# A change to a kernel

A Trainium2 kernel in raw Bass. Each change is traced through the code before it is run; then its result is given, and at the end why.

## The inputs

From the reference program:

~~~python
D_MODEL = 1024
BATCH = 1
SEQ = 512
DEPTH = 1
GRID_W = 64
CTX_LEN = 256
D_MIX = D_MODEL
HEAD_DIM = 64
RW_W = D_MIX // 4
RW_H = RW_W // HEAD_DIM
RW_DH = HEAD_DIM
RW_LW = 64
RW_LA = 64
RW_LG = 128
NA_W = D_MIX // 2
NA_H = NA_W // HEAD_DIM
NA_KR = 8
NA_KC = 16
SC_W = D_MIX - RW_W - NA_W
SC_K = 3
PEER_H = 8
PEER_NKEYS = 128
PEER_N = PEER_NKEYS * PEER_NKEYS
PEER_DQ = 256
PEER_TOPK = 16
PEER_CHUNK = 128
NORM_EPS = 1e-6
GN_EPS = 64e-5
NEG_INF = -1e30
IN_SPLITS = (RW_W, RW_W, RW_W, 2 * RW_LW, 2 * RW_LA, RW_LG, NA_W, NA_W, NA_W, SC_W, SC_W, SC_W)
D_IN = sum(IN_SPLITS)
DEPTH_2 = 2
MEM_LEN = 256
ROPE_THETA = 10000.0
BLOCK = 128
SWA_HEADS = 8
SWA_KV_HEADS = 2
SWA_WINDOW = 128
MLA_HEADS = 8
MLA_Q_RANK = 384
MLA_KV_RANK = 256
MLA_NOPE_DIM = 64
MLA_ROPE_DIM = 32
MLA_V_DIM = 64
A_Q = SWA_HEADS * HEAD_DIM
A_KV = SWA_KV_HEADS * HEAD_DIM
EVEN_IN = A_Q + 2 * A_KV + MLA_Q_RANK + MLA_KV_RANK + MLA_ROPE_DIM
DIL_HEADS = D_MODEL // HEAD_DIM
X_HEADS = 4
def setup_inputs(seed=0):
    out = dict(first_inputs(seed))
    for name, value in second_inputs(seed + 1).items():
        if name != "x":
            out[name + "_2"] = value
    return out
def setup_inputs(seed=0):
    import zlib
    import numpy as np
    out = dict(_drawn_inputs(seed))
    spreads = {}
    factors = {'norm1_g': 6.08,
     'norm2_g': 8.0,
     'rw_w_up': 8.0,
     'rw_a0': 8.0,
     'rw_a_up': 2.726,
     'rw_k_k': 8.0,
     'rw_k_a': 8.0,
     'rw_lnx_g': 8.0,
     'na_rpb': 8.0,
     'l0_mix_norm_2': 8.0,
     'l0_sinks_2': 8.0,
     'l0_q_norm_2': 8.0,
     'l0_kv_norm_2': 8.0,
     'l0_x_norm_2': 8.0,
     'l0_mem_norm_2': 8.0,
     'l0_ffn_norm_2': 6.38,
     'l1_mix_norm_2': 8.0,
     'l1_x_norm_2': 8.0,
     'l1_mem_norm_2': 8.0,
     'l1_ffn_norm_2': 19.692,
     'final_norm_2': 7.886}
    for name, (base, spread) in spreads.items():
        noise = np.random.default_rng([zlib.crc32(name.encode()), seed]).standard_normal(out[name].shape)
        drawn = base * np.exp(spread * noise) if base else spread * noise
        out[name] = jnp.asarray(drawn.astype(out[name].dtype))
    for name, factor in factors.items():
        out[name] = (out[name] * factor).astype(out[name].dtype)
    return out
~~~

## The kernel

This version passes the check below. Parts that the changes do not touch are left out, as marked.

~~~python
from contextlib import ExitStack
import numpy as np
import concourse.bass as bass
from concourse import mybir
F32 = mybir.dt.float32
U32 = mybir.dt.uint32
I32 = mybir.dt.int32
ACT = mybir.ActivationFunctionType
ALU = mybir.AluOpType
AX = mybir.AxisListType.X
P = 128
D = 1024
# ... lines 13 to 24 left out
    def up(self, key):
        self.value += self.step
        assert self.at.setdefault(key, self.value) == self.value, key
        return self.sem, self.step
# ... lines 29 to 36 left out
    def wait_ge(self, signal, key):
        if not self.counting:
            v = signal.at[key]
            if self.met.get(signal, 0) < v:
                self.met[signal] = v
                self.e.wait_ge(signal.sem, v)
    def up(self, signal, key=None):
        self.steps += 1
        self.latest = signal, (self.steps if key is None else key)
        return signal.up(self.latest[1])
# ... lines 47 to 49 left out
    def claim(self, place, signal, key):
        if place in self.over:
            self.wait_ge(*self.over[place])
        self.over[place] = signal, key
# ... lines 54 to 76 left out
def constants():
# ... lines 78 to 109 left out
    c0 = np.clip(ci - 8, 0, 48)
# ... lines 111 to 129 left out
class Signals:
    def __init__(self, nc, ctx):
        self.nc, self.ctx, self.made = nc, ctx, {}
    def get(self, name, step):
        if name not in self.made:
            self.made[name] = Signal(self.ctx.enter_context(self.nc.semaphore(name)), step)
# ... lines 136 to 140 left out
    def counted(self):
        for s in self.made.values():
            s.value = 0
    def forget(self):
        for s in self.made.values():
# ... lines 146 to 148 left out
def memory(k, A, PS):
    C = k.C
    k.bank = [PS[:, 512 * b:512 * b + 512] for b in range(8)]
# ... lines 152 to 155 left out
    for name in ("ident", "ones", "headones", "flip", "rot64", "rot96", "cols"):
        k.K[name] = A.take(C[name].shape[1])
# ... lines 158 to 196 left out
    a.S = [A.take(width) for _ in range(2)]
# ... lines 198 to 238 left out
    S, na = k.S, k.na
# ... lines 240 to 245 left out
def prelude_sp(k, p):
    S, I, na = k.S, k.I, k.na
# ... lines 248 to 253 left out
    for n, (dst, src) in enumerate(k.rows_of):
# ... lines 255 to 276 left out
def prelude_pe(k, p):
    S = k.S
# ... lines 279 to 288 left out
    for j, (tag, sq, n) in enumerate((("lat", k.sq_x, T), ("ctx", k.sq_ctx, TC))):
# ... lines 290 to 315 left out
def prelude_act(k, p):
    S = k.S
# ... lines 318 to 322 left out
    for j, name in enumerate(("c", "c_ctx")):
# ... lines 324 to 331 left out
    for j, (tag, r, n) in enumerate((("lat", k.rstd, T), ("ctx", k.rstd_ctx, TC))):
# ... lines 333 to 338 left out
    for j, (tag, x) in enumerate((("lat", k.HT), ("ctx", k.HC))):
# ... lines 340 to 343 left out
def prelude_dve(k, p):
    S, na = k.S, k.na
# ... lines 346 to 367 left out
    for j, (tag, x) in enumerate((("lat", k.HT), ("ctx", k.HC))):
# ... lines 369 to 373 left out
    S, na = k.S, k.na
# ... lines 375 to 380 left out
    S = k.S
# ... lines 382 to 396 left out
    S = k.S
# ... lines 398 to 400 left out
        ins = p.e.matmul(k.bank[7][:, 2 * f:2 * f + 2], k.ada_sum[:, f // 4, f % 4 * P:f % 4 * P + P], k.ones[:, 0:2], start=True,
                         stop=True, skip_group_check=True)
    ins.then_inc(*p.up(S.ada_turned, 1))
def ada_rest_dve(k, p):
    S = k.S
# ... lines 406 to 413 left out
        ins = p.e.matmul(k.bank[b][0:m, 0:n], k.W[slot][:, c, 0:m], rhs(c), start=c == 0, stop=c == c_n - 1,
                         skip_group_check=True)
    ins.then_inc(*p.up(k.S.proj_filled, key))
def load_w(k, p, slot, pieces, key):
    p.claim(("w", slot), k.S.proj_filled, key)
    for j, (c0, w, n, src) in enumerate(pieces):
        p.e.dma_start(k.W[slot][:, 0:n, c0:c0 + w], src).then_inc(
            *p.up(k.S.landed(f"w{slot}"), key if j == len(pieces) - 1 else (key, j)))
class Work:
    def __init__(self, steps):
        self.steps, self.has_qk = steps, steps is None
    def advance(self, n):
        for _ in range(n):
            if self.steps is not None and next(self.steps, None) == "qk":
                self.has_qk = True
    def to_qk(self):
        while not self.has_qk:
            self.advance(1)
def attention_order(a):
    n = len(a.units(0))
    yield "scores", 0
    yield "values", 0
# ... lines 436 to 446 stand in the diff
            if a.ends_tile(u - 1):
                ended.append(u - 1)
        for x in waiting:
            yield "store", x
    yield "rest", 0
    for x in ended:
        yield "store", x
    yield "output", n - 1
    yield "store", n - 1
def before(a, i, u, back):
    n = len(a.units(0))
    j = i * n + u - back
    return None if j < 0 else (a.name, j // n, j % n)
# ... lines 460 to 465 stand in the diff
    barrier(k, p, a.name + "<")
    for i in range(a.n):
        work = Work(a.prep_pe(k, p, a, i + 1) if i + 1 < a.n else None)
        units = a.units(i)
        for step, u in attention_order(a):
            key = a.name, i, u
            if step == "project":
                work.advance(u)
                continue
            if step == "rest":
                run(work.steps)
                continue
            if step == "next":
                work.to_qk()
                continue
            if step == "values":
                a.values_pe(k, p, a, i)
                continue
# ... lines 484 to 502 stand in the diff
                for b in group:
                    p.claim(("bank", b), (S.act_weights, S.dve_weights)[u % 2], key)
                s = a.S[u % 2]
                for j in range(m // P):
                    ins = p.e.transpose(k.PS[:, group[0] * 512 + j * P:group[0] * 512 + j * P + P], s[:, j * P:j * P + P],
                                        k.ident)
                ins.then_inc(*p.up(S.weights_filled, key))
            elif step == "output":
                p.wait_ge((S.act_weights, S.dve_weights)[u % 2], key)
                p.wait_ge(S.values_ready, a.values_at(i))
                p.claim(("bank", a.out), S.output_scaled, key)
                pt = a.PT[u % 2]
# ... lines 515 to 518 left out
            elif step == "store":
                p.wait_ge(S.output_scaled, key)
                p.claim(("bank", a.store), (S.act_stored, S.dve_stored)[tile % 2], key)
                p.e.transpose(k.bank[a.store][:, 0:P], a.O[tile], k.ident).then_inc(*p.up(S.store_filled, key))
    barrier(k, p, a.name + ">")
def attention_act(k, p, a):
    S = k.S
    run(a.prep_act(k, p, a, 0))
    barrier(k, p, a.name + "<")
    for i in range(a.n):
        work = Work(a.prep_act(k, p, a, i + 1) if i + 1 < a.n else None)
        units = a.units(i)
        for step, u in attention_order(a):
            key = a.name, i, u
            if step == "project":
                work.advance(u)
                continue
            if step == "rest":
                run(work.steps)
                continue
            if step == "next":
                work.to_qk()
                continue
            if step == "values":
                a.values_act(k, p, a, i)
                continue
            tile, c0, w, qa, ka, va, bias, sink = units[u]
            m, nb = ka.shape[1], 0 if bias is None else bias.shape[1]
            if step == "scores":
                group, s, cols = a.scores[u % len(a.scores)], a.S[u % 2], a.small[:, u % 4, :]
# ... lines 549 to 552 left out
                p.wait_ge(S.scores_low, key)
                if nb:
                    last = nb == m and sink is None
                    p.e.activation(s[:, 0:nb], s[:, 0:nb], ACT.Exp, bias=low, scale=-1.0, accum_out=cols[:, 2:3]).then_inc(
                        *(p.up(S.weights_exp, key) if last else p.up(S.scalar_step)))
                if nb < m:
                    c = 3 if nb else 2
                    p.e.activation(s[:, nb:m], k.PS[:, group[0] * 512 + nb:group[0] * 512 + m], ACT.Exp, bias=low, scale=-1.0,
                                   accum_out=cols[:, c:c + 1]).then_inc(*p.up(S.weights_exp, key))
                if sink is not None:
                    p.e.activation(cols[:, 3:4], sink, ACT.Exp, bias=low, scale=-1.0).then_inc(*p.up(S.weights_exp, key))
            elif step == "weights" and u % 2 == 0:
                group = a.weights[u % len(a.weights)]
# ... lines 566 to 569 left out
                p.e.activation(a.PT[0][:, 0:m], k.PS[:, group[0] * 512:group[0] * 512 + m],
                               ACT.Copy).then_inc(*p.up(S.act_weights, key))
            elif step == "store" and tile % 2 == 0:
# ... lines 573 to 575 left out
def attention_dve(k, p, a):
    S = k.S
# ... lines 578 to 580 left out
    for i in range(a.n):
        work = Work(a.prep_dve(k, p, a, i + 1) if i + 1 < a.n else None)
        units = a.units(i)
        for step, u in attention_order(a):
            key = a.name, i, u
            if step == "project":
                work.advance(u)
                continue
            if step == "rest":
                run(work.steps)
                continue
            if step == "next":
                work.to_qk()
                if i + 1 < a.n:
                    p.wait_ge(S.scores_filled, key)
                    a.finish_dve(k, p, a, i + 1)
                continue
            if step == "values":
                continue
            tile, c0, w, qa, ka, va, bias, sink = units[u]
            m, nb = ka.shape[1], 0 if bias is None else bias.shape[1]
            cols = a.small[:, u % 4, :]
            low = cols[:, 0:1]
            if step == "scores":
                group, s = a.scores[u % len(a.scores)], a.S[u % 2]
                ps = k.PS[:, group[0] * 512:group[0] * 512 + m]
# ... lines 607 to 610 left out
                p.wait_ge(S.scores_filled, key)
                if nb:
                    last = nb == m and sink is None
                    p.e.tensor_tensor_reduce(out=s[:, 0:nb], in0=ps[:, 0:nb], in1=bias, scale=1.0, scalar=FAR, op0=ALU.add,
                                             op1=ALU.min, accum_out=low).then_inc(
                                                 *p.up(S.scores_low if last else S.scores_biased, key))
                if nb < m:
                    c = 1 if nb else 0
                    p.e.tensor_reduce(cols[:, c:c + 1], ps[:, nb:m], AX, ALU.min).then_inc(
                        *(p.up(S.vector_step) if nb else p.up(S.scores_low, key)))
                    if nb:
                        p.in_order()
                        p.e.tensor_tensor(low, low, cols[:, 1:2], ALU.min).then_inc(*p.up(S.scores_low, key))
                if sink is not None:
                    p.in_order()
                    p.e.tensor_tensor(low, low, sink, ALU.min).then_inc(*p.up(S.scores_low, key))
            elif step == "weights" and u % 2 == 1:
                group = a.weights[u % len(a.weights)]
# ... lines 629 to 632 left out
                p.e.tensor_copy(a.PT[1][:, 0:m],
                                k.PS[:, group[0] * 512:group[0] * 512 + m]).then_inc(*p.up(S.dve_weights, key))
            elif step == "output":
                p.wait_ge(S.weights_exp, key)
                if sink is not None or 0 < nb < m:
# ... lines 638 to 641 left out
                if c0 == 0 and i:
                    p.wait_ge(S.store_filled, (a.name, i - 1, a.end_of(tile)))
                p.wait_ge(S.output_filled, key)
                p.e.tensor_scalar(a.O[tile][:, c0:c0 + w], k.bank[a.out][:, 0:w], cols[:, 4:5], None,
                                  ALU.mult).then_inc(*p.up(S.output_scaled, key))
            elif step == "store" and tile % 2 == 1:
# ... lines 648 to 650 left out
NARROW = dict(scores=((0,), (1,)), weights=((2,), (3,)), out=4, store=5)
WIDE = dict(scores=((0, 1), (2, 3)), weights=((4, 5),), out=6, store=6)
def attend(a, name, n, banks, rate, first, dst):
    a.name, a.n, a.rate = name, n, rate
    a.scores, a.weights, a.out, a.store = banks["scores"], banks["weights"], banks["out"], banks["store"]
    a.dst = lambda i, tile: dst[:, i + first, tile * P:tile * P + P]
    a.values_at = lambda i: (name, i)
def two_heads(a, units):
    a.units = units
# ... lines 660 to 663 left out
        ins = p.e.matmul(k.bank[b][0:m, 0:n], k.W[slot][:, c, 0:m], rhs(c), start=c == 0, stop=c == c_n - 1,
                         skip_group_check=True)
# ... lines 666 to 675 left out
        ins = p.e.transpose(k.bank[b][:, j * P:j * P + P], v_f[:, j * P:j * P + P], k.ident)
# ... lines 677 to 681 left out
def rotary_act(k, p, m, raw, b, scale, key, former=None, n=T):
# ... lines 683 to 687 left out
def rotary_pe(k, p, m, rot, raw, b, key, n=T):
# ... lines 689 to 692 left out
def rotary_dve(k, p, m, raw, parts, cos, sin, b, key, n=T):
# ... lines 694 to 699 left out
def na_bias_pe(k, p, i):
    S, na = k.S, k.na
    p.wait_ge(S.landed(f"bias{i}"), (2 * i + 1, 1))
    for h in (2 * i, 2 * i + 1):
        for j, (c0, m) in enumerate(NA_PARTS):
            p.claim(("bank", 7), S.bias_kept, (h, j))
            p.e.matmul(k.bank[7][:, 0:m * 64], k.K["flip"], na.bias[:, h, c0 * 64:(c0 + m) * 64], start=True, stop=True,
                       skip_group_check=True).then_inc(*p.up(S.bias_filled, (h, j)))
            yield
def na_bias_dve(k, p, i):
    S, na = k.S, k.na
    for h in (2 * i, 2 * i + 1):
        for j, (c0, m) in enumerate(NA_PARTS):
            yield
            part = na.bias[:, h, c0 * 64:(c0 + m) * 64].rearrange("p (a b) -> p a b", b=64)
# ... lines 715 to 721 left out
def na_prep_sp(k, p, a, i):
    for j, col in enumerate(NA_COLUMNS):
# ... lines 724 to 729 left out
def na_prep_pe(k, p, a, i):
    S = k.S
    for j in range(3):
        p.wait_ge(S.landed(f"w{j}"), ("na", i))
        for part, (src, n) in enumerate(((k.HT, T), (k.HC, TC))[:2 if j else 1]):
# ... lines 735 to 744 left out
def na_prep_act(k, p, a, i):
    S = k.S
    for j, dst in enumerate((a.q_n, a.k_n, a.v_f)):
        for part, (c0, n) in enumerate(((0, T), (T, TC))[:2 if j else 1]):
            key = "na", i, j, part
            yield from pauses(DC)
            if j % 2 == 0:
                if i and j == 0:
                    p.wait_ge(S.qk_ready, ("na", i - 1))
# ... lines 754 to 756 left out
                p.e.activation(dst[:, c0:c0 + n], k.bank[7][:, 0:n], ACT.Copy,
# ... lines 758 to 762 left out
def na_prep_dve(k, p, a, i):
    S = k.S
    for j in range(3):
        for part, (c0, n) in enumerate(((0, T), (T, TC))[:2 if j else 1]):
            key = "na", i, j, part
            yield from pauses(DC)
            if j == 1:
                p.in_order()
                p.wait_ge(S.proj_filled, key)
                p.e.tensor_copy(a.k_n[:, c0:c0 + n], k.bank[7][:, 0:n]).then_inc(*p.up(S.dve_emptied, key))
# ... lines 773 to 775 left out
def na_finish_dve(k, p, a, i):
    S = k.S
# ... lines 778 to 780 left out
    p.e.tensor_copy(a.k_s, a.k_n).then_inc(*p.up(S.qk_ready, ("na", i)))
# ... lines 782 to 790 left out
def na_setup(k):
    a = k.na
    attend(a, "na", 4, WIDE, 3, 2, k.OT)
    def units(i):
        return [(qt, 64 * h, 64, a.q_s[64 * h:64 * h + 64, qt * P:qt * P + P], a.k_s[64 * h:64 * h + 64, :],
                 lambda j, h=h: a.v_t[:, j, 64 * h:64 * h + 64],
                 a.bias[:, 2 * i + h, (7 - 2 * qt) * 64:(15 - 2 * qt) * 64], None) for qt in range(TT) for h in range(2)]
# ... lines 798 to 801 left out
    S, rw = k.S, k.rw
# ... lines 803 to 881 left out
    rw.sum = lat[:, 0:4 * P].rearrange("p (a b) -> p a b", b=P)
# ... lines 883 to 906 left out
    S, rw, I = k.S, k.rw, k.I
# ... lines 908 to 916 left out
    S, rw = k.S, k.rw
# ... lines 918 to 921 left out
        for b, (c0, w) in enumerate(HALVES):
# ... lines 923 to 957 left out
def rwkv_inputs_act(k, p):
    S, rw, cg = k.S, k.rw, k.cg
    ka = cg["rw_k_a"]
# ... lines 961 to 999 left out
def rwkv_inputs_dve(k, p):
    S, rw, cg = k.S, k.rw, k.cg
    ka, Z = cg["rw_k_a"], rw.Z
    p.e.tensor_scalar(rw.omka, ka, -1.0, 1.0, ALU.mult, ALU.add).then_inc(*p.up(S.vector_step))
# ... lines 1004 to 1033 left out
    S, rw = k.S, k.rw
# ... lines 1035 to 1046 left out
    S, rw = k.S, k.rw
# ... lines 1048 to 1057 left out
    S = k.S
# ... lines 1059 to 1098 left out
def chunk_pe(k, p, c):
    S, rw = k.S, k.rw
# ... lines 1101 to 1103 left out
    p.wait_ge(S.chunk_kept, (c, "inputs" if c >= 4 else "keys"))
# ... lines 1105 to 1110 left out
        bank = chunk_bank(k, B, c, step)
# ... lines 1112 to 1117 left out
        bank = chunk_bank(k, B, c, step)
# ... lines 1119 to 1123 left out
        bank = chunk_bank(k, B, c, step)
# ... lines 1125 to 1155 left out
def chunk_inputs_act(k, p, c):
    S, rw = k.S, k.rw
    B, x = rw.sets[c % 2], c // 2 % 2
    if c >= 2:
        p.wait_ge(S.chunk_kept, (c - 2, "keys"))
# ... lines 1161 to 1171 left out
    p.wait_ge(S.chunk_kept, (c, "keys"))
# ... lines 1173 to 1177 left out
    S, rw = k.S, k.rw
# ... lines 1179 to 1199 left out
    S, rw = k.S, k.rw
# ... lines 1201 to 1223 left out
    S, rw = k.S, k.rw
# ... lines 1225 to 1254 left out
    S, rw = k.S, k.rw
# ... lines 1256 to 1262 left out
    bank = chunk_bank(k, B, c, 0)
# ... lines 1264 to 1302 left out
    S, rw = k.S, k.rw
# ... lines 1304 to 1333 left out
def state_pe(k, p, c, between):
    S, rw = k.S, k.rw
# ... lines 1336 to 1343 left out
        ins = p.e.matmul(o, B.AB[c // 2 % 2][:, s, :], S0[:, s, :], start=False, stop=True, skip_group_check=True)
# ... lines 1345 to 1350 left out
        ins = p.e.matmul(k.bank[b][:, s * P:s * P + P], B.Tb[:, s, :], rw.RH[:, s, :], start=True, stop=True, skip_group_check=True)
# ... lines 1352 to 1358 left out
        ins = p.e.matmul(o, B.Bt[:, s, :], rw.U[:, s, :], start=False, stop=True, skip_group_check=True)
    ins.then_inc(*p.up(S.state_filled, (c, "sum" if c >= 4 else "last")))
def outputs_pe(k, p, c):
    S, rw = k.S, k.rw
# ... lines 1363 to 1369 left out
        ins = p.e.matmul(o, rw.U[:, s, :], B.M1R[:, s, :], start=False, stop=True, skip_group_check=True)
    ins.then_inc(*p.up(S.state_filled, (c, "last")))
    yield
def state_dve(k, p, c, between):
    S, rw = k.S, k.rw
# ... lines 1375 to 1384 left out
    p.wait_ge(S.state_filled, (c, "sum" if c >= 4 else "last"))
    p.e.tensor_tensor(rw.sum, k.bank[b].rearrange("p (s n) -> p s n", n=P), S0, ALU.add).then_inc(*p.up(S.state_kept, (c, "sum")))
    p.wait_ge(S.decay_exp, (c, 1))
    for s in range(4):
# ... lines 1389 to 1392 left out
        p.e.tensor_scalar(S1[:, s, :], rw.sum[:, s, :], e1, None, ALU.mult).then_inc(
            *(p.up(S.state_ready, c) if s == 3 else p.up(S.vector_step)))
def outputs_dve(k, p, c):
    S, rw = k.S, k.rw
# ... lines 1397 to 1405 left out
def chunks(k, p, part, state, outputs):
    k.rw.turn = 0
    for c in range(0, 12, 2):
        both = [part(k, p, c), part(k, p, c + 1)]
        while both:
            both = [x for x in both if next(x, x) is not x]
# ... lines 1412 to 1422 left out
    S, rw = k.S, k.rw
# ... lines 1424 to 1426 left out
        ins = p.e.matmul(k.bank[4 + h][:, TH * g:TH * g + TH], k.headones, rw.YT[:, g, half(h)], start=True, stop=True,
                         skip_group_check=True)
    ins.then_inc(*p.up(S.head_filled, ("mean", h)))
def heads_spread_pe(k, p, h):
    S, rw = k.S, k.rw
# ... lines 1432 to 1436 left out
    S, rw = k.S, k.rw
# ... lines 1438 to 1445 left out
    S, rw, cg = k.S, k.rw, k.cg
# ... lines 1447 to 1477 left out
    S = k.S
# ... lines 1479 to 1490 left out
    S = k.S
# ... lines 1492 to 1503 left out
    S = k.S
# ... lines 1505 to 1511 left out
    S = k.S
# ... lines 1513 to 1516 left out
    S = k.S
# ... lines 1518 to 1520 left out
        ins = p.e.matmul(k.bank[7][:, 0:TH], k.ones, k.HT[:, c, half(h)], start=c == 0, stop=c == DC - 1, skip_group_check=True)
    ins.then_inc(*p.up(S.norm_filled, ("norm2", h)))
def norm2_root_act(k, p, h):
    S = k.S
# ... lines 1525 to 1528 left out
    S = k.S
# ... lines 1530 to 1534 left out
    S = k.S
# ... lines 1536 to 1539 left out
    S = k.S
# ... lines 1541 to 1545 left out
    S = k.S
# ... lines 1547 to 1555 left out
    S = k.S
# ... lines 1557 to 1616 left out
def peer_memory(k, A):
# ... lines 1618 to 1620 left out
    first = A.take(2, D)
    e.ACC = [first[:, 0, :], first[:, 1, :], e.H2[:, 0, :], e.H2[:, 1, :]]
    e.first = first
# ... lines 1624 to 1651 left out
def choice_loads(k, p, q):
    S = k.S
    h = CHOICES[q][0]
    ws, ks, _, _ = choice_buffers(k, q)
    keys = k.I["peer_sub_keys"][0].rearrange("h p n d -> n (h p) d")
    for j in range(2):
# ... lines 1658 to 1661 left out
        p.e.dma_start(ks[j], keys[:, 2 * h + j, :]).then_inc(*p.up(S.landed(f"w{2 + j}"), ("keys", q, j)))
# ... lines 1663 to 1679 left out
def scores_pe(k, p, q):
    S, e = k.S, k.peer
# ... lines 1682 to 1694 left out
    def keys(j):
        p.wait_ge(S.landed(f"w{2 + j}"), ("keys", q, j))
        p.claim(("bank", 6), S.subkeys_ready, (q, j))
        p.e.transpose(k.bank[6][:, 0:P], ks[j], k.ident).then_inc(*p.up(S.keys_turned, (q, j)))
    def scores(j):
# ... lines 1700 to 1715 left out
    S, e = k.S, k.peer
# ... lines 1717 to 1780 left out
    S = k.S
# ... lines 1782 to 1792 left out
    S, e = k.S, k.peer
# ... lines 1794 to 1844 left out
def gathers():
    turn = 0
    for combine, dots in peer_units():
        first = dots is not None and dots[1] < 2
# ... lines 1849 to 1856 left out
    S, e = k.S, k.peer
    tables = {"u": k.I["peer_u"][0], "v": k.I["peer_v"][0]}
    for slot, key in gathers():
# ... lines 1860 to 1863 left out
        elif j in on_pe(t):
# ... lines 1865 to 1908 left out
    S, e = k.S, k.peer
# ... lines 1910 to 1921 left out
                        p.claim(("bank", b), S.tile_added, (t, half))
# ... lines 1923 to 1928 left out
    S, e = k.S, k.peer
# ... lines 1930 to 1948 left out
    S, e = k.S, k.peer
# ... lines 1950 to 1996 left out
def second_memory(k, A):
# ... lines 1998 to 2021 left out
    for h, a in enumerate(k.half):
# ... lines 2023 to 2025 left out
        a.sum, a.sq, a.late = k.SUMSQ, k.rstd, h == 1
# ... lines 2027 to 2030 left out
        if h == 0:
# ... lines 2032 to 2036 left out
            both = flat(a.dil_k)[0:96, 4 * TH:8 * TH]
            a.S, a.PT = [A.take(TH) for _ in range(2)], [A.take(TH) for _ in range(2)]
        else:
# ... lines 2040 to 2045 left out
            both = B.take(4 * TH)[0:96]
# ... lines 2047 to 2061 left out
    S = k.S
# ... lines 2063 to 2092 left out
    S = k.S
# ... lines 2094 to 2137 left out
    S = k.S
# ... lines 2139 to 2172 left out
    S = k.S
# ... lines 2174 to 2236 left out
def load_wide(k, p, key, pieces, over=None):
# ... lines 2238 to 2240 left out
    for j, (dst, src) in enumerate(pieces(k.wide[d])):
        p.e.dma_start(dst, src).then_inc(*p.up(k.S.landed(f"wide{d}"), (key, j)))
def landed_wide(k, p, key, last=0):
# ... lines 2244 to 2246 left out
def by_columns(w, c0, n, chunks=DC):
    return lambda slot: [(slot.rearrange("p (c n) -> p c n", n=256)[:, 0:chunks, 0:n], columns(w, c0, n))]
def product_pe(k, p, out, left, right, c_n, done=None, ready=None, group=4, made=None):
    for c in range(c_n):
        if ready is not None:
            p.wait_ge(made or k.S.normed, (ready, c))
        ins = p.e.matmul(out, left(c), right(c), start=c == 0, stop=c == c_n - 1, skip_group_check=True)
        if c == c_n - 1 and done is not None:
            ins.then_inc(*p.up(*done))
        if c % group == group - 1 or c == c_n - 1:
            yield MM * (c % group + 1)
def product_pause(c_n, group=4):
    for c in range(c_n):
        if c % group == group - 1 or c == c_n - 1:
            yield MM * (c % group + 1)
def early_product_pe(k, p, a, bank, w, norm, source, done):
    for x in range(2):
        yield from product_pe(k, p, bank[:, TH * x:TH * x + TH], lambda c: w[:, c, P * x:P * x + P], lambda c: a.u[:, c, :], DC,
                              (k.S.proj_filled, done) if x else None, norm, made=k.S.act_scaled)
# ... lines 2266 to 2272 left out
def squares_of(a, i, tag=None):
    if a.late and tag is not None and tag[0] == "experts":
        return flat(a.u[:, 2 * i:2 * i + 2, :])
    return (a.sum, a.sq, a.raw[:, 0, :], a.raw[:, 1, :])[i]
def square_act(k, p, a, tag, i, norm=None, gain=None):
    S = k.S
# ... lines 2279 to 2283 left out
def sum_dve(k, p, a, tag, i):
    S = k.S
    p.wait_ge(S.residual_squared, (tag, i))
    p.in_order()
    p.e.tensor_tensor(a.sum, a.sum, squares_of(a, i), ALU.add).then_inc(*p.up(S.residual_summed, (tag, i)))
# ... lines 2289 to 2293 left out
def norm_sum_pe(k, p, a, tag, source, b=3):
    S = k.S
# ... lines 2296 to 2299 left out
    parts = (a.sum[:, 0:TH], a.sum[:, TH:T], last[:, 0:TH], last[:, TH:T])
    for j, x in enumerate(parts):
        ins = p.e.matmul(k.bank[b][:, 0:TH], k.ones, x, start=j == 0, stop=j == 3, skip_group_check=True)
    ins.then_inc(*p.up(S.norm_filled, tag))
def eighths_sum_pe(k, p, a, tag, source):
    S = k.S
# ... lines 2306 to 2308 left out
        ins = p.e.matmul(k.bank[3][:, 0:TH], k.ones, a.u[:, c, :], start=c == 0, stop=c == DC - 1, skip_group_check=True)
# ... lines 2310 to 2325 left out
    S = k.S
# ... lines 2327 to 2341 left out
    S = k.S
# ... lines 2343 to 2369 left out
    S, e, h = k.S, k.peer, a.h_id
# ... lines 2371 to 2388 left out
    S = k.S
# ... lines 2390 to 2400 left out
class Unit:
    def __init__(self, tile, c0, w, q, keys, values, bias, sink, ready, values_at, ends, dst, block, mark=None):
        self.tile, self.c0, self.w, self.q, self.keys, self.values = tile, c0, w, q, keys, values
        self.bias, self.sink, self.ready, self.values_at, self.ends, self.dst = bias, sink, ready, values_at, ends, dst
        self.block, self.mark = block, mark
        self.m = sum(x.shape[1] for x in keys)
        self.nb = 0 if bias is None else bias.shape[1]
class Fill:
    def __init__(self, steps):
        self.steps, self.marks, self.held = steps, set(), None
    def take(self, n, unit):
        while n:
            if self.held is not None and self.held > unit:
                return
            self.held, x = None, next(self.steps, None)
# ... lines 2416 to 2420 left out
            elif x[0] == "after":
                self.held = x[1]
            else:
                self.marks.add(x)
    def until(self, mark, unit):
        while mark is not None and mark not in self.marks:
            assert self.held is None or self.held <= unit
            yield from self.take(1, unit)
    def rest(self):
        yield from self.take(10**6, 10**6)
def unit_order(units):
    n = len(units)
    yield "scores", 0
# ... lines 2434 to 2444 stand in the diff
            if units[u - 1].ends:
                ended.append(u - 1)
        yield "pause", u
    yield "rest", 0
    for x in ended:
        yield "store", x
    yield "output", n - 1
    yield "store", n - 1
def stores_of(k, a, name, units):
    out = {}
    for u, x in enumerate(units):
        if x.ends:
            out.setdefault(x.block, []).append((stored_by(k, a, x.tile), (name, u)))
    return out
def weights_by(k, a, u):
    return k.S.act_weights if a.h_id == 0 or u % 2 == 0 else k.S.dve_weights
def stored_by(k, a, tile):
# ... lines 2462 to 2469 stand in the diff
            filled = 0
            for n in fill.take(rate, min(u + 1, len(units) - 1)):
                filled += n
                yield n
        elif step == "rest":
            yield from fill.rest()
        elif step == "pause":
# ... lines 2477 to 2494 stand in the diff
            p.wait_ge(S.weights_exp, key)
            p.claim(("bank", 4), weights_by(k, a, u), key)
            for j in range(x.m // P):
                ins = p.e.transpose(k.bank[4][:, j * P:j * P + P], a.S[u % 2][:, j * P:j * P + P], k.ident)
            ins.then_inc(*p.up(S.weights_filled, key))
        elif step == "output":
            if filled < 4 * MM:
                occupied(k, p, a, 1, 5)
            p.wait_ge(weights_by(k, a, u), key)
            p.wait_ge(*x.values_at)
            p.claim(("bank", 5), S.output_scaled, key)
            for j, values in enumerate(x.values):
# ... lines 2507 to 2509 left out
        elif step == "store":
            p.wait_ge(S.output_scaled, key)
            p.claim(("bank", 4), stored_by(k, a, x.tile), key)
            p.e.transpose(k.bank[4][:, 0:P], a.O[x.tile], k.ident).then_inc(*p.up(S.store_filled, key))
def units_act(k, p, a, name, units, fill, rate):
    S = k.S
    for step, u in unit_order(units):
        x, key = units[u], (name, u)
        cols = a.small[:, u % 4, :]
        low = cols[:, 0:1]
        if step == "fill":
            yield from fill.take(rate, min(u + 1, len(units) - 1))
        elif step == "rest":
            yield from fill.rest()
        elif step == "pause":
            yield unit_cost(x)
        elif step == "scores":
# ... lines 2527 to 2530 left out
            p.wait_ge(S.scores_low, key)
            if x.nb:
                last = x.nb == x.m and x.sink is None
                p.e.activation(s[:, 0:x.nb], s[:, 0:x.nb], ACT.Exp, bias=low, scale=-1.0, accum_out=cols[:, 2:3]).then_inc(
                    *(p.up(S.weights_exp, key) if last else p.up(S.scalar_step)))
            if x.nb < x.m:
                c = 3 if x.nb else 2
                p.e.activation(s[:, x.nb:x.m], bank[:, x.nb:x.m], ACT.Exp, bias=low, scale=-1.0,
                               accum_out=cols[:, c:c + 1]).then_inc(*p.up(S.weights_exp, key))
            if x.sink is not None:
                p.e.activation(cols[:, 3:4], x.sink, ACT.Exp, bias=low, scale=-1.0).then_inc(*p.up(S.weights_exp, key))
        elif step == "weights" and weights_by(k, a, u) is S.act_weights:
# ... lines 2543 to 2546 left out
        elif step == "store" and stored_by(k, a, x.tile) is S.act_stored:
            p.wait_ge(S.store_filled, key)
            p.e.activation(x.dst, k.bank[4][:, 0:P], ACT.Copy).then_inc(*p.up(S.act_stored, key))
def units_dve(k, p, a, name, units, fill, rate):
    S, stored = k.S, {}
    for step, u in unit_order(units):
        x, key = units[u], (name, u)
        cols = a.small[:, u % 4, :]
        low = cols[:, 0:1]
        if step == "fill":
            yield from fill.take(rate, min(u + 1, len(units) - 1))
        elif step == "rest":
            yield from fill.rest()
        elif step == "pause":
            yield unit_cost(x)
        elif step == "scores":
# ... lines 2563 to 2567 left out
            p.wait_ge(S.scores_filled, key)
            if x.nb:
                last = x.nb == x.m and x.sink is None
                p.e.tensor_tensor_reduce(out=s[:, 0:x.nb], in0=bank[:, 0:x.nb], in1=x.bias, scale=1.0, scalar=FAR, op0=ALU.add,
                                         op1=ALU.min, accum_out=low).then_inc(*p.up(S.scores_low if last else S.scores_biased, key))
            if x.nb < x.m:
                c = 1 if x.nb else 0
                p.e.tensor_reduce(cols[:, c:c + 1], bank[:, x.nb:x.m], AX, ALU.min).then_inc(
                    *(p.up(S.vector_step) if x.nb else p.up(S.scores_low, key)))
                if x.nb:
                    p.in_order()
                    p.e.tensor_tensor(low, low, cols[:, 1:2], ALU.min).then_inc(*p.up(S.scores_low, key))
            if x.sink is not None:
                p.in_order()
                p.e.tensor_tensor(low, low, x.sink, ALU.min).then_inc(*p.up(S.scores_low, key))
        elif step == "weights" and weights_by(k, a, u) is S.dve_weights:
# ... lines 2584 to 2587 left out
        elif step == "output":
            p.wait_ge(S.weights_exp, key)
            if x.sink is not None or 0 < x.nb < x.m:
# ... lines 2591 to 2594 left out
            if x.c0 == 0 and x.tile in stored:
                p.wait_ge(S.store_filled, stored[x.tile])
            p.wait_ge(S.output_filled, key)
            p.e.tensor_scalar(a.O[x.tile][:, x.c0:x.c0 + x.w], k.bank[5][:, 0:x.w], cols[:, 4:5], None,
# ... lines 2599 to 2601 left out
        elif step == "store" and stored_by(k, a, x.tile) is S.dve_stored:
            p.wait_ge(S.store_filled, key)
            p.e.tensor_copy(x.dst, k.bank[4][:, 0:P]).then_inc(*p.up(S.dve_stored, key))
def rotate_act(k, p, a, j, src, scale, key, rows=P, made=None):
    n = src.shape[1]
    p.wait_ge(made or k.S.proj_filled, key)
    p.e.activation(a.raw[0:rows, j, 0:n], src, ACT.Copy, **({} if scale is None else dict(scale=scale))).then_inc(
        *p.up(k.S.raw_ready, key))
def rotate_pe(k, p, a, j, out, rot, key, rows=P):
    n = out.shape[1]
# ... lines 2612 to 2616 left out
def rotate_dve(k, p, a, j, out, dst, cos, sin, key, rows=P):
    n = out.shape[1] // TH
# ... lines 2619 to 2638 left out
def inputs_pe(k, p, a):
    S, h = k.S, a.h_id
    norm = "l0_mix", h
    def two(bank, name, last=0):
# ... lines 2643 to 2646 left out
    for j, name in enumerate(("q0", "q1", "k")):
# ... lines 2648 to 2680 left out
def inputs_act(k, p, a):
    S, h = k.S, a.h_id
    for j in range(2):
        yield from inputs_pauses(2)
        rotate_act(k, p, a, j, k.bank[2 + j], -0.125, ("in", h, f"q{j}"), made=S.dve_scaled if a.late else None)
# ... lines 2686 to 2716 left out
    S, h = k.S, a.h_id
# ... lines 2718 to 2749 left out
def latent_pe(k, p, a):
    S, h = k.S, a.h_id
# ... lines 2752 to 2754 left out
    for j, (c0, c1) in enumerate(((0, 3), (3, 5))):
        for c in range(c0, c1):
            ins = p.e.matmul(k.bank[6][:, TH * j:TH * j + TH], k.ones, a.squares[:, c, :], start=c == c0, stop=c == c1 - 1,
# ... lines 2758 to 2801 left out
def latent_act(k, p, a):
    S, h = k.S, a.h_id
# ... lines 2804 to 2813 left out
    for i in range(4):
# ... lines 2815 to 2822 left out
        for j in range(2):
# ... lines 2824 to 2826 left out
            if i >= 2:
                p.wait_ge(S.scores_filled, latent_last(a, i - 2))
# ... lines 2829 to 2839 left out
def latent_dve(k, p, a):
    S, h = k.S, a.h_id
# ... lines 2842 to 2859 left out
    for i in range(4):
# ... lines 2861 to 2865 left out
        if i >= 2:
            p.wait_ge(S.scores_filled, latent_last(a, i - 2))
# ... lines 2868 to 2870 left out
def even_units(k, a):
    h, out = a.h_id, []
    for i in range(4):
        for t in range(2):
            qt = 2 * h + t
            first = max(qt - 1, 0)
# ... lines 2877 to 2896 left out
def cross_pe(k, p, a, l, source):
    S, h = k.S, a.h_id
    norm = f"x_norm{l}", h
    for j in range(2):
# ... lines 2901 to 2905 left out
        for x in range(2):
            yield from product_pe(k, p, k.bank[6 + j][:, TH * x:TH * x + TH], lambda c: w[:, c, P * x:P * x + P],
                                  lambda c: (a.u if a.late else a.h)[:, c, :], DC, (S.proj_filled, ("xq", l, h, j)) if x else None,
                                  norm, made=S.act_scaled if a.late else None)
def cross_act(k, p, a, l):
    S, h = k.S, a.h_id
# ... lines 2912 to 2937 left out
    S, h = k.S, a.h_id
# ... lines 2939 to 2969 left out
    S, h = k.S, a.h_id
# ... lines 2971 to 2986 left out
    S, h = k.S, a.h_id
# ... lines 2988 to 3014 left out
    S, h = k.S, a.h_id
# ... lines 3016 to 3041 left out
def dilated_act(k, p, a):
    S, h = k.S, a.h_id
    for i in range(4):
        if i >= 2:
            yield "after", 8 * (i - 2) + 7
        for j, (b, name) in enumerate(((6, "q"), (0, "k"))):
# ... lines 3048 to 3050 left out
            rotate_act(k, p, a, j, k.bank[b], None if j else -0.125, ("dil", h, name, i),
                       made=S.dve_scaled if a.late and i == 0 and j == 0 else None)
# ... lines 3053 to 3058 left out
def dilated_dve(k, p, a):
    S, h = k.S, a.h_id
    for i in range(4):
# ... lines 3062 to 3068 left out
        if i >= 2:
            p.wait_ge(S.scores_filled, (("dil", h), 8 * (i - 2) + 7))
# ... lines 3071 to 3075 left out
def dilated_units(k, a):
    h, out = a.h_id, []
    for x in range(8):
        i = x // 2
        for t in range(2):
            qt = 2 * h + t
            for g in range(2):
                rows = slice(64 * g, 64 * g + 64)
                keys = [a.dil_k[rows, x, 0:P * t + P]]
                values = [a.dil_v[:, j, P * x + 64 * g:P * x + 64 * g + 64] for j in range(t + 1)]
                if h:
                    first = k.half[0]
                    keys = [first.dil_k[rows, x, :]] + keys
# ... lines 3089 to 3094 left out
    S, h = k.S, a.h_id
# ... lines 3096 to 3103 left out
    S, h = k.S, a.h_id
# ... lines 3105 to 3246 left out
def sync_program(k, p):
    I = k.I
# ... lines 3249 to 3258 left out
    S = k.S
# ... lines 3260 to 3306 left out
        k.I, k.C, k.out, k.S = I, C, out, Signals(nc, ctx)
# ... lines 3308 to 3353 left out
~~~

## The check

Each version is built for the chip and then run in the instruction-level simulator with its race detector on. The run must end, and the outputs must be finite and agree with the reference within bounds. A version can fail by a data race, a semaphore race, a deadlock, NaN or inf, wrong values, a read of memory that it has not written, or a refusal by the build. The simulator fills memory that was never written with NaN and refuses most reads of bytes that still belong to an earlier tile. The race detector takes semaphore waits and drains, with what follows from them, as order. Queue order serves between TensorE's matmuls and transposes, except in the row-tile case below; on another engine it does not order a compute instruction's write after an earlier compute instruction's read, whatever the distance. It also counts as data races, when nothing orders them, two engines on one PSUM bank and 32-partition quadrant, reads included; two matmuls from different row tiles of one tiling mode into one bank and quadrant; and two Pool instructions in which different Q7 cores both read or both write the same 16 partitions, the cores being counted from each operand's start partition. A wait on an engine's compute instruction covers its earlier compute instructions. Most reads of SBUF or PSUM bytes last written under another tensor's name are refused, padding included.

## Change 1, to the kernel above

~~~diff
--- before.py
+++ after.py
@@ -436,11 +436,13 @@
     ended = []
     for u in range(n):
         waiting, ended = ended, []
-        if u + 1 < n:
+        if u + 1 == n:
+            yield "next", u
+        elif u % 2 == 0:
             yield "scores", u + 1
-        else:
-            yield "next", u
         yield "project", a.rate
+        if u % 2 and u + 1 < n:
+            yield "scores", u + 1
         yield "weights", u
         if u:
             yield "output", u - 1
@@ -460,6 +462,20 @@
 def attention_sp(k, p, a):
     for i in range(a.n):
         a.prep_sp(k, p, a, i)
+def heads_scores_pe(k, p, a, i, units, first):
+    S, m = k.S, units[first][4].shape[1]
+    p.wait_ge(S.qk_ready, (a.name, i))
+    both = [(u, a.scores[u % 2]) for u in (first, first + 1)]
+    for u, group in both:
+        p.claim(("bank", group[0]), S.scores_biased, (a.name, i, u))
+        p.claim(("bank", group[1]), S.weights_exp, (a.name, i, u))
+    for j in range(2):
+        n = min(512, m - 512 * j)
+        for u, group in both:
+            ins = p.e.matmul(k.bank[group[j]][:, 0:n], units[u][3], units[u][4][:, 512 * j:512 * j + n], start=True, stop=True,
+                             skip_group_check=True)
+            if j:
+                ins.then_inc(*p.up(S.scores_filled, (a.name, i, u)))
 def attention_pe(k, p, a):
     S = k.S
     run(a.prep_pe(k, p, a, 0))
@@ -484,19 +500,8 @@
             tile, c0, w, qa, ka, va, bias, sink = units[u]
             m, nb = ka.shape[1], 0 if bias is None else bias.shape[1]
             if step == "scores":
-                p.wait_ge(S.qk_ready, (a.name, i))
-                group = a.scores[u % len(a.scores)]
-                if nb == m:
-                    p.claim(("bank", group[0]), S.scores_low if sink is None else S.scores_biased, key)
-                elif nb:
-                    p.claim(("bank", group[0]), S.scores_biased, key)
-                for b in group[1 if nb else 0:]:
-                    p.claim(("bank", b), S.weights_exp, key)
-                for j, b in enumerate(group):
-                    n = min(512, m - 512 * j)
-                    ins = p.e.matmul(k.bank[b][:, 0:n], qa, ka[:, 512 * j:512 * j + n], start=True, stop=True,
-                                     skip_group_check=True)
-                ins.then_inc(*p.up(S.scores_filled, key))
+                if u % 2 == 0:
+                    heads_scores_pe(k, p, a, i, units, u)
             elif step == "weights":
                 p.wait_ge(S.weights_exp, key)
                 group = a.weights[u % len(a.weights)]
@@ -2434,11 +2439,14 @@
     ended = []
     for u in range(n):
         waiting, ended = ended, []
-        if u + 1 < n:
+        paired = both_halves(units, u + 1)
+        if u + 1 < n and not paired:
             yield "scores", u + 1
         for x in waiting:
             yield "store", x
         yield "fill", u
+        if paired:
+            yield "scores", u + 1
         yield "weights", u
         if u:
             yield "output", u - 1
@@ -2462,8 +2470,28 @@
     return k.S.act_stored if a.h_id == 0 or tile == 0 else k.S.dve_stored
 def unit_cost(unit):
     return unit.m * 5 + 300
+def both_halves(units, u):
+    return (u + 1 < len(units) and units[u].c0 == 0 and units[u + 1].c0 == 64 and units[u].q.shape[0] == 64
+            and units[u + 1].q.shape[0] == 64)
+def unit_scores_pe(k, p, name, units, group):
+    S = k.S
+    for u in group:
+        x = units[u]
+        for ready in x.ready:
+            p.wait_ge(*ready)
+        if x.nb < x.m:
+            p.claim(("bank", 2 + u % 2), S.weights_exp, (name, u))
+        else:
+            p.claim(("bank", 2 + u % 2), S.scores_low if x.sink is None else S.scores_biased, (name, u))
+    for j in range(len(units[group[0]].keys)):
+        for u in group:
+            x, c0 = units[u], sum(y.shape[1] for y in units[u].keys[:j])
+            ins = p.e.matmul(k.bank[2 + u % 2][:, c0:c0 + x.keys[j].shape[1]], x.q, x.keys[j], start=True, stop=True,
+                             skip_group_check=True)
+            if j == len(x.keys) - 1:
+                ins.then_inc(*p.up(S.scores_filled, (name, u)))
 def units_pe(k, p, a, name, units, fill, rate):
-    S, filled = k.S, 0
+    S, filled, made = k.S, 0, set()
     for step, u in unit_order(units):
         x, key = units[u], (name, u)
         if step == "fill":
@@ -2477,18 +2505,11 @@
             yield unit_cost(x)
         elif step == "scores":
             yield from fill.until(x.mark, u - 1)
-            for ready in x.ready:
-                p.wait_ge(*ready)
-            b = 2 + u % 2
-            if x.nb < x.m:
-                p.claim(("bank", b), S.weights_exp, key)
-            else:
-                p.claim(("bank", b), S.scores_low if x.sink is None else S.scores_biased, key)
-            c0 = 0
-            for j, keys in enumerate(x.keys):
-                ins = p.e.matmul(k.bank[b][:, c0:c0 + keys.shape[1]], x.q, keys, start=True, stop=True, skip_group_check=True)
-                c0 += keys.shape[1]
-            ins.then_inc(*p.up(S.scores_filled, key))
+            if u in made:
+                continue
+            group = (u, u + 1) if both_halves(units, u) else (u,)
+            made.update(group)
+            unit_scores_pe(k, p, name, units, group)
         elif step == "weights":
             if filled < 4 * MM:
                 occupied(k, p, a, 1, 4)
~~~

### Trace

1. The diff, in order.
   - `attention_order`: "scores" for even units moves after "project"; "next" still comes at the last unit.
   - `heads_scores_pe`: new, issues units `first` and `first+1` into both score groups, with waits on `qk_ready`, `scores_biased`, `weights_exp` and increments of `scores_filled`.
   - `attention_pe`: calls it at even units and does nothing at odd ones.
   - `unit_order`: a paired "scores" moves after "fill".
   - `both_halves`, `unit_scores_pe`: new, banks `2 + u % 2`, matmuls interleaved by key block.
   - `units_pe`: set `made`, second unit of a pair skipped.

2. Shapes of the neighbourhood attention. `WIDE` gives score groups (0,1) and (2,3), weights (4,5), out and store 6. The units run over `qt` and then `h`, so with T=512 and 128-row tiles there are 8 units and u%2 equals h. Keys span 512+256=768 columns and the bias (15-7)*64=512, so nb=512 and m=768. In the new function j=0 takes n=512 and j=1 takes n=256, into `group[0]` and `group[1]`. Unit tuple indices 3 and 4 are `qa` and `ka`. `NARROW` would break `group[1]`, but the printed setup of `na` uses `WIDE`.

3. Do the claims match the removed block? There, 0 < nb < m led to `scores_biased` on the first bank and `weights_exp` on the second. The new lines claim the same signals, and `qk_ready` is kept. The DVE raises `scores_biased` because `last` is false. Every removed wait survives for this shape.

4. Order by hand.
   - Start: PE issues scores 0 and 1, then values.
   - u=0: "scores 1" is empty on PE; ACT and DVE process unit 1; project; weights 0.
   - u=1: project; PE issues scores 2 and 3; weights 1; output 0.
   - u=2: scores 3 on ACT and DVE; project; weights 2; output 1.
   - u=5: project; scores 6 with 7.
   - u=6: scores 7.
   - u=7: "next", project, weights 7, output 6, then the rest.
   Each of 0 to 7 is yielded once.

5. Can the pair 2,3 wait on something behind itself? It needs biased 0 and 1 and exp 0 and 1. ACT and DVE do scores 0 and 1 before weights 0 and before their "scores 2". Their project at u=1 precedes scores 2 just as PE's does, so projection handshakes stay aligned. Weights 0 is already in the PE queue. No cycle arises.

6. Does writing unit 3's scores early damage unit 1? Banks 2 and 3 are read by the DVE minimum and by ACT's exponential. `weights_exp` of unit 1 follows `scores_low` of unit 1, which follows both DVE reads. The SBUF buffer `a.S[1]` is written only in DVE/ACT "scores 3", after weights 1 in every stream, as before. The lines guarding that buffer at 607 to 610 are left out, but the relative order of scores u after weights u-2 is unchanged. The lead of PE is confined to PSUM.

7. Next-head boundary: "next" on DVE waits `scores_filled` of unit 7 before `finish_dve` overwrites q and k. Unit 7's matmuls were issued with unit 6, so that wait is met and covers unit 6 too. The following scores 0 claims all four banks against (i-1,6) and (i-1,7), which ACT finishes before its own tail. This holds.

8. Values now follow scores 1 on PE instead of preceding it. If `values_pe` claimed bank 3, it would wait for unit 1's exponential while ACT still sits in its "values" step. The deciding bank is in left-out lines. The printed allocation gives scores 0 to 3 entirely to scores, so nothing printed shows such a clash; it stays a residual risk.

9. Row tiles. h=0 starts at partition 0 and h=1 at 64, K=64, so neighbouring matmuls sit in different row tiles and may overlap. Banks in issue order are 0, 2, 1, 3: no bank is shared by the two tiles, and over all trips h=0 keeps 0,1 and h=1 keeps 2,3. The increments are u then u+1, in key order. The Trainium skill's tensor engine page states that matmuls complete in program order, so waiting for u's value cannot be met by u+1 first. `Signal.up` gives values in that same order.

10. `unit_order` with pairs beginning at even u: scores 0 (PE 0,1); u=0 yields scores 1; u=1 gives fill, scores 2 (PE 2,3), weights 1. Pair 2,3 needs units 0 and 1 read out, and ACT/DVE have passed scores 1 by then. If a pair begins at an odd index, unit u+1's bank belonged to u-1, whose softmax scores are also already in ACT's stream. `x.nb < x.m` and the other claim branches are carried over unchanged.

11. `fill.take(rate, min(u + 1, ...))` assumed scores u+1 was already issued. Can a released fill step now wait on scores not yet queued? Dilated steps release after 7 and 15 (i=2, i=3). With 8 units per i those are second heads, already issued with 6 and 14. For u=6, `both_halves(units, 7)` is false since c0 would be 64, so the old order holds. Latent steps release after `latent_last`; latent queries have 64+32=96 rows, so `q.shape[0] == 64` rejects them and their scores stay before the fill. The suspicion closes on these parities, the latter subject to unit lines left out.

12. Marks and `ready`: `fill.until(x.mark, u - 1)` runs for the first unit only before both sets of `ready` waits. A second unit with a later mark would make PE wait on its own unissued work. For dilated units both g values share x, so share i; the mark lines are left out, and the loops shown put both heads in one projection block. The second unit's `until` later still runs before `continue`, keeping fill streams consistent with ACT and DVE.

13. `unit_scores_pe` loops over the first unit's key count. In the dilated code both g have the same t and h, hence equal lists; c0 sums earlier widths, at most 512 columns per bank. Banks 2 and 3 differ between row tiles, and `scores_filled` is raised once per unit, u before u+1. All operands are those formerly issued.

14. Weighing: no certain fault was found. The riskiest new access is unit u+1's early overwrite of its score bank, closed by the `weights_exp`/`scores_biased`/`scores_low` claims on unit u-1. The remaining risk is a deadlock through an unseen values bank or mark. The forecast is that the version passes.

Verdict before the run: it passes the check (chance of passing: 80 in 100).

### Result

The version passed the check. It also gave the right result on a Trainium2 chip.

## Why change 1 passed

A near version deadlocked:

~~~text
DeadlockException: Deadlock detected!
simulate(): machine quiescent with 44 timeline(s) still parked — deadlock:
  core 0 I-1069: parked on SemWait { wait: SyncWait { sync_type: semaphore, id: 127, ant_name: Some("act_emptied"), wait_mode: sem_ge_imm, wait_value: Some(4), wait_reg: None }, receive_overhead_ns: 29 }
  core 0 I-11516: parked on SemWait { wait: SyncWait { sync_type: semaphore, id: 222, ant_name: Some("scores_low"), wait_mode: sem_ge_imm, wait_value: Some(3), wait_reg: None }, receive_overhead_ns: 8 }
[cut]
~~~

From that version to this one (the hunks that bear on the fault; 2 others are left out):

~~~diff
--- before.py
+++ after.py
@@ -437,9 +437,11 @@
     for u in range(n):
         waiting, ended = ended, []
-        if u + 1 < n:
+        if u + 1 == n:
+            yield "next", u
+        elif u % 2 == 0:
             yield "scores", u + 1
-        else:
-            yield "next", u
         yield "project", a.rate
+        if u % 2 and u + 1 < n:
+            yield "scores", u + 1
         yield "weights", u
         if u:
@@ -481,12 +483,9 @@
     for i in range(a.n):
         work = Work(a.prep_pe(k, p, a, i + 1) if i + 1 < a.n else None)
-        units, pending = a.units(i), None
+        units = a.units(i)
         for step, u in attention_order(a):
             key = a.name, i, u
             if step == "project":
                 work.advance(u)
-                if pending is not None:
-                    heads_scores_pe(k, p, a, i, units, pending)
-                    pending = None
                 continue
             if step == "rest":
@@ -502,8 +501,6 @@
             m, nb = ka.shape[1], 0 if bias is None else bias.shape[1]
             if step == "scores":
-                if u == 0:
-                    heads_scores_pe(k, p, a, i, units, 0)
-                elif u % 2 == 0:
-                    pending = u
+                if u % 2 == 0:
+                    heads_scores_pe(k, p, a, i, units, u)
             elif step == "weights":
                 p.wait_ge(S.weights_exp, key)
@@ -2443,9 +2440,12 @@
     for u in range(n):
         waiting, ended = ended, []
-        if u + 1 < n:
+        paired = both_halves(units, u + 1)
+        if u + 1 < n and not paired:
             yield "scores", u + 1
         for x in waiting:
             yield "store", x
         yield "fill", u
+        if paired:
+            yield "scores", u + 1
         yield "weights", u
         if u:
@@ -2492,5 +2492,5 @@
                 ins.then_inc(*p.up(S.scores_filled, (name, u)))
 def units_pe(k, p, a, name, units, fill, rate):
-    S, filled, made, pending = k.S, 0, set(), ()
+    S, filled, made = k.S, 0, set()
     for step, u in unit_order(units):
         x, key = units[u], (name, u)
@@ -2500,6 +2500,4 @@
                 filled += n
                 yield n
-            unit_scores_pe(k, p, name, units, pending)
-            pending = ()
         elif step == "rest":
             yield from fill.rest()
@@ -2512,8 +2510,5 @@
             group = (u, u + 1) if both_halves(units, u) else (u,)
             made.update(group)
-            if len(group) == 2 and u:
-                pending = group
-            else:
-                unit_scores_pe(k, p, name, units, group)
+            unit_scores_pe(k, p, name, units, group)
         elif step == "weights":
             if filled < 4 * MM:
~~~

The easiest break is a lost common order of the engines' streams. PE, ACT and DVE all walk `attention_order` or `unit_order`, so moving a paired "scores" there moves PE, ACT and DVE together: `if u % 2 and u + 1 < n: yield "scores", u + 1` stands after `yield "project", a.rate`, and `if paired: yield "scores", u + 1` after `yield "fill", u`.

The near version kept "scores" before project and fill for ACT and DVE and held back only PE, with `pending = u` and `unit_scores_pe(k, p, name, units, pending)` issued after the projection steps. ACT then reaches `p.wait_ge(S.scores_low, key)` for the held unit before doing its projection share. PE's share can need a projection bank emptied by ACT, and the scores ACT awaits are queued behind it.

The message fits: I-1069 is parked on `act_emptied` at 4 and I-11516 on `scores_low` at 3. The third `scores_low` is the first head's unit 2, the first unit held back (unit 0 was issued at once), if nothing earlier raises it. Likely I-1069 is PE and I-11516 ACT; the message names no engine, and the line waiting on `act_emptied` is left out.

Bank reuse stays guarded by the claims on `scores_biased`, `scores_low` and `weights_exp`. The rule comes from the code and the message: an engine must not wait on work queued behind something that needs that engine's own later work.

The trace in hindsight. The forecast was right. Steps 4 and 5 decided it: "ACT and DVE do scores 0 and 1 before weights 0 and before their "scores 2"", with projection kept aligned across the three streams. Step 4 names the order but not the hazard of holding back PE alone.

Step 8 is true: "Values now follow scores 1 on PE instead of preceding it". The old order yielded "scores" 0, "values" 0, then "scores" 1, so values did precede unit 1's matmuls; the step's doubt about `values_pe`'s bank is settled by the pass. 

Steps 8, 11 and 12 rested on left-out lines: the values bank, the latent rows and the dilated marks. The pass settles these doubts for this shape.

To carry over. When one engine's instructions are moved past interleaved projection work in streams that share a step order, check that the consumers' waits move past the same work, so that none blocks before its own share of it.
